# A change to a kernel

A Trainium2 kernel in Tile. Each change is traced through the code before it is run; then its result is given, and at the end why.

## The inputs

From the reference program:

~~~python
D_MODEL = 1024
BATCH = 1
SEQ = 512
DEPTH = 1
F32 = jnp.float32
EPS = 1e-6
MEM_LEN = 256
GRID_W = 64
CONV_W = 3
ML_HEADS = 4
ML_HEAD_DIM = 128
ML_WIDTH = ML_HEADS * ML_HEAD_DIM
ML_CHUNK = 64
NA_HEADS = 8
NA_HEAD_DIM = 64
NA_WIDTH = NA_HEADS * NA_HEAD_DIM
NA_WIN_ROWS_MAX = 8
NA_WIN_COLS = 16
XA_HEADS = 4
XA_HEAD_DIM = 128
XA_WIDTH = XA_HEADS * XA_HEAD_DIM
N_BRANCHES = 3
D_FF = 2816
IN_SPLITS = (ML_WIDTH, ML_WIDTH, ML_WIDTH, ML_WIDTH, 4 * ML_HEADS, 3 * NA_WIDTH, XA_WIDTH, N_BRANCHES * D_MODEL)
IN_WIDTH = sum(IN_SPLITS)
NEG_INIT = -1e30
kernel_name = "hybrid_mlstm_natten_memxattn_block"
_drawn_inputs = setup_inputs
def setup_inputs(seed: int = 0) -> dict:
    key = jax.random.key(seed)
    ks = jax.random.split(key, 24)
    def dense(k, shape, fan_in):
        return jax.random.normal(k, shape, F32) * (fan_in ** -0.5)
    def gain(k, shape):
        return 1.0 + 0.05 * jax.random.normal(k, shape, F32)
    def small(k, shape, scale):
        return scale * jax.random.normal(k, shape, F32)
    L = DEPTH
    return {
        "x": jax.random.normal(ks[0], (BATCH, SEQ, D_MODEL), F32),
        "mem": jax.random.normal(ks[1], (BATCH, MEM_LEN, D_MODEL), F32),
        "mix_norm_g": gain(ks[2], (L, D_MODEL)),
        "w_in": dense(ks[3], (L, D_MODEL, IN_WIDTH), D_MODEL),
        "b_ml_igate": small(ks[4], (L, 2, ML_HEADS), 0.1),
        "b_ml_fgate": jnp.linspace(3.0, 6.0, ML_HEADS, dtype=F32) + small(ks[5], (L, 2, ML_HEADS), 0.1),
        "w_ml_conv": dense(ks[6], (L, CONV_W, 2 * ML_WIDTH), CONV_W),
        "b_ml_conv": small(ks[7], (L, 2 * ML_WIDTH), 0.02),
        "ml_norm_g": gain(ks[8], (L, ML_WIDTH)),
        "na_rpb": small(ks[9], (L, NA_HEADS, 2 * NA_WIN_ROWS_MAX - 1, 2 * NA_WIN_COLS - 1), 0.1),
        "mem_norm_g": gain(ks[10], (L, D_MODEL)),
        "w_mem_kv": dense(ks[11], (L, D_MODEL, 2 * XA_WIDTH), D_MODEL),
        "b_merge_gate": small(ks[12], (L, N_BRANCHES * D_MODEL), 0.02),
        "w_br_ml": dense(ks[13], (L, ML_WIDTH, D_MODEL), ML_WIDTH),
        "w_br_na": dense(ks[14], (L, NA_WIDTH, D_MODEL), NA_WIDTH),
        "w_br_xa": dense(ks[15], (L, XA_WIDTH, D_MODEL), XA_WIDTH),
        "w_out": dense(ks[16], (L, D_MODEL, D_MODEL), D_MODEL),
        "ffn_norm_g": gain(ks[17], (L, D_MODEL)),
        "w_ffn_up": dense(ks[18], (L, D_MODEL, 2 * D_FF), D_MODEL),
        "w_ffn_conv": dense(ks[19], (L, CONV_W, D_FF), CONV_W),
        "b_ffn_conv": small(ks[20], (L, D_FF), 0.02),
        "w_ffn_down": dense(ks[21], (L, D_FF, D_MODEL), D_FF),
        "final_norm_g": gain(ks[22], (D_MODEL,)),
    }
def setup_inputs(seed=0):
    import zlib
    import numpy as np
    out = dict(_drawn_inputs(seed))
    spreads = {}
    factors = {'b_ml_igate': 36.913,
     'b_ml_conv': 8.0,
     'ml_norm_g': 14.486,
     'na_rpb': 26.037,
     'mem_norm_g': 8.0,
     'b_merge_gate': 8.0,
     'b_ffn_conv': 16.286,
     'ffn_norm_g': 4.592}
    for name, (base, spread) in spreads.items():
        noise = np.random.default_rng([zlib.crc32(name.encode()), seed]).standard_normal(out[name].shape)
        drawn = base * np.exp(spread * noise) if base else spread * noise
        out[name] = __import__('jax').numpy.asarray(drawn.astype(out[name].dtype))
    for name, factor in factors.items():
        out[name] = (out[name] * factor).astype(out[name].dtype)
    return out
~~~

## The kernel

This version passes the check below. Parts that the changes do not touch are left out, as marked.

~~~python
import math
from contextlib import ExitStack
import numpy as np
import concourse.bass as bass
import concourse.tile as tile
from concourse import mybir
from concourse.masks import make_identity
from concourse._compat import with_exitstack
F32 = mybir.dt.float32
F32R = mybir.dt.float32r
AF = mybir.ActivationFunctionType
ALU = mybir.AluOpType
AX = mybir.AxisListType
P = 128
S = 512
D = 1024
KT = D // P
NT = S // P
M = 256
DFF = 2816
FT = DFF // P
HF = FT // 2
HB = (HF + 1) // 2
Hf = S // 2
NU = 15
WARM = 14
RM, RB = 0.7, 1.45
RATE = 1.0
EPS = 1e-6
NEG = -1e30
BW = 1088
GAP = 16
HI256 = 48
HWD, HWT = 544, 576
UNIT = 2112
ROWS, GW = 8, 64
CW = (0, 8, 24, 32)
C_ML = (128.0 ** -0.5) / 4.0
XSC = 128.0 ** -0.5
GK = math.sqrt(2.0 / math.pi) * 0.044715
GC = 1.0 / 0.044715
TMC, TMK = (272, 512, 256), (4, 2, 4)
CUTS = ((0, 128, 256, 512, 1024), (0, 1024))
VEC = {}
_o = 0
for _n, _w in (("ffn_g", 8), ("mem_g", 8), ("fin_g", 8), ("mlw", 24), ("mlb", 8),
               ("mgb", 24), ("ffw", 66), ("ffb", 22), ("mlng", 4)):
    VEC[_n] = _o
    _o += _w
NVEC = _o
SUMS = {"nak": 0.5, ("g", 0): 0.75, ("g", 2): 1.0, "out": 0.5, "ua": 0.5}
PRODUCTS = (("B11", "T3"), ("B21", "T1", "T2", "B22", "T4"))
QUARTERS = ("B11", "B12", "B21", "B22")
def block_list():
    L = []
    for i in range(4):
# ... lines 57 to 80 left out
BLOCKS = block_list()
BINDEX = {}
# ... lines 83 to 89 left out
QSIZE = P * 512 * HF
QCUT = (0, P * 512 * 4, P * 512 * 8, QSIZE)
QOFF = {}
# ... lines 93 to 95 left out
WTOTAL = _off
BCOLS = {n: (lambda k: P) for n in ("mlk", "o", "xaq", "memk", "naq", "nak", "g", "out", "ua", "uu")}
# ... lines 98 to 101 left out
def hybrid_block(ctx, tc, xg, xT, memT, wflat, vecs, gbias, nabias, out):
    nc = tc.nc
    V, A, G, PE, SY = nc.vector, nc.scalar, nc.gpsimd, nc.tensor, nc.sync
    cp = ctx.enter_context(tc.tile_pool(name="cp", bufs=1))
    wp = ctx.enter_context(tc.tile_pool(name="wp", bufs=3))
    up = ctx.enter_context(tc.tile_pool(name="up", bufs=NU))
    sp = ctx.enter_context(tc.tile_pool(name="sp", bufs=7))
    tp = ctx.enter_context(tc.tile_pool(name="tp", bufs=2))
    mmp = ctx.enter_context(tc.tile_pool(name="mmp", bufs=4, space=bass.MemoryType.PSUM))
    atp = ctx.enter_context(tc.tile_pool(name="atp", bufs=4, space=bass.MemoryType.PSUM))
    dp = ctx.enter_context(tc.tile_pool(name="dp", bufs=1, space=bass.MemoryType.DRAM))
    uid = [0]
    def nm(s):
        uid[0] += 1
        return f"{s}_{uid[0]}"
    def unit(dt=F32):
        return up.tile([P, UNIT], dt, tag="unit", name=nm("u"))
    def scr(n=512):
        return sp.tile([P, S], F32, tag="scr", name=nm("s"))[:, :n]
    def tiny(n):
        return tp.tile([P, 32], F32, tag="tiny", name=nm("y"), bufs=12)[:, :n]
    def mmps():
        return mmp.tile([P, 512], F32, tag="mm", name=nm("mm"))
    def atps():
        return atp.tile([P, 512], F32, tag="at", name=nm("at"))
    wsum = {(n, c): dp.tile([QCUT[c + 1] - QCUT[c]], F32, name=f"wsum_{n}_{c}") for n in ("T1", "T2", "T3", "T4") for c in range(3)}
    wide = lambda a: a.rearrange("(p n) -> p n", n=1024)
    def quarter(n, c):
        return wide(wsum[n, c] if (n, c) in wsum else wflat[QOFF[n] + QCUT[c]:QOFF[n] + QCUT[c + 1]])
    def sum_steps():
        for d, n, m in (("T3", "B12", "B22"), ("T1", "B11", "B12"), ("T2", "T1", "B22"), ("T4", "T2", "B21")):
            for i in range(6):
                after = yield
                c = i % 3
                mark = G.tensor_copy(tiny(1), after[:, 0:1].bitcast(F32)).ins
                with tc.issue_after(mark):
                    if i < 3:
                        G.dma_start(quarter(d, c), quarter(n, c))
                    else:
                        G.dma_start(quarter(d, c), quarter(m, c), accum_op=ALU.add, max_dma_last_dim=8192)
# ... lines 142 to 144 left out
    def sum_step(rate, ws):
        nsum[0] += rate
        if nsum[0] >= 1:
            nsum[0] -= 1
            try:
                sums.send(ws[0][1])
            except StopIteration:
                pass
    raws, split = {}, {}
    RAW_AHEAD, SPLIT_AHEAD = 3, 1
    st = {"raw": 0, "split": 0}
    def emit_raw(i):
        key, n = BLOCKS[i]
        _, off, _ = BINDEX[key]
        if key[:2] == ("dn", "T4"):
# ... lines 160 to 162 left out
            for j, r in enumerate(raws[i]):
                SY.dma_start(r, src[:, j * S:(j + 1) * S])
            return
        r = wp.tile([P, BW], F32, tag="raw", name=nm("wr"), bufs=3)
# ... lines 167 to 171 left out
        if key[0] == "dn":
            c = key[2] // 2
            src, off = (wsum[key[1], c], off - QCUT[c]) if (key[1], c) in wsum else (wflat, QOFF[key[1]] + off)
        SY.dma_start(r[:, :n], src[off:off + P * n].rearrange("(p n) -> p n", p=P))
    def halves(i):
        n, c = BLOCKS[i][1], BCOLS[BLOCKS[i][0][0]](BLOCKS[i][0])
        k = n // c
        k0 = k if n <= HWD else (k + 1) // 2
        return c, [(0, k0)] + ([(k0, k)] if k0 < k else [])
    lw = []
    def lastw(k):
        if not lw:
            lw.extend(unit(F32R) for _ in range(3))
        q = slice(k % 2 * 1024, k % 2 * 1024 + 512)
        return lw[k // 2][:, q], lw[k // 2][:, q.start + 512:q.stop + 512]
    def emit_split(i):
# ... lines 188 to 191 left out
        for a, b in hs:
# ... lines 193 to 195 left out
            else:
                h = wp.tile([P, HWT], F32R, tag="hi", name=nm("wh"), bufs=4)
                l = wp.tile([P, HWT], F32R, tag="lo", name=nm("wl"), bufs=4)
# ... lines 199 to 206 left out
                st["lo"] = V.tensor_tensor(l[:, u:v], src, h[:, u:v].bitcast(F32), op=ALU.subtract).ins
# ... lines 208 to 211 left out
        i, _, n = BINDEX[key]
# ... lines 213 to 224 left out
    def mm3(ps, lh, ll, rh, rl, start, stop):
        PE.matmul(ps, lh, rh, start=start, stop=False)
        PE.matmul(ps, lh, rl, start=False, stop=False)
        st["mm"] = PE.matmul(ps, ll, rh, start=False, stop=stop).ins
    def split_act(h, l, src, scale=1.0):
        A.activation(h, src, AF.Copy, scale=scale)
        V.scalar_tensor_tensor(l, src, scale, h.bitcast(F32), op0=ALU.mult, op1=ALU.subtract)
    vec = cp.tile([P, NVEC], F32, name="vec")
    gb = cp.tile([P, 16], F32, name="gbf")
    def vcol(name, i):
        o = VEC[name] + i
        return vec[:, o:o + 1]
    xk = []
    def load_x(k):
        if k < KT:
            t = scr()
            SY.dma_start(t, xT[k])
            xk.append(t)
    one = nc.const_aps.tensor(1.0, [P, 256], mybir.dt.bfloat16)
    pw = atps()
    for _ in range(WARM):
        PE.matmul(pw[:, :256], one[:, :P], one, start=True, stop=True)
    xgt = cp.tile([P, KT + S], F32, name="xgt")
# ... lines 248 to 251 left out
    A.dma_start(*w0[0])
    SY.dma_start(xgt[:, :xgc], xg[:P * xgc].rearrange("(p n) -> p n", p=P))
    SY.dma_start(xgt[:, xgc:], xg[P * xgc:].rearrange("(p n) -> p n", p=P))
    A.dma_start(*w0[1])
    SY.dma_start(*w0[2])
    wk = unit()[:, :2 * P]
    koff = BINDEX[("mlk", 0)][1]
    SY.dma_start(wk.rearrange("p (f n) -> p f n", f=2),
                 wflat[koff:koff + 2 * P * D].rearrange("(f p n) -> p f n", f=2, p=P)[:, :, :P])
    load_x(1)
    SY.dma_start(*w0[3])
    load_x(2)
    SY.dma_start(*w1[0])
    load_x(3)
    A.activation(cp.tile([P, 2], F32, name="first"), nc.const_aps.tensor(1.0, [P, 2], F32), AF.Tanh)
    SY.dma_start(vec, vecs)
    cp.tile([P, GAP], F32, name="gap")
    ident = cp.tile([P, P], F32, name="ident")
    make_identity(nc, ident)
    ones = cp.tile([P, P], F32, name="ones")
    G.memset(ones, 1.0)
    onesr = cp.tile([P, P], F32R, name="onesr")
    G.memset(onesr.bitcast(F32), 1.0)
    nhalf = cp.tile([P, 16], F32, name="nhalf")
    G.memset(nhalf, -0.5)
    msk = []
    for d in range(2):
        sgn = 1 if d == 0 else -1
        m = cp.tile([P, P], F32, name=f"msk{d}")
# ... lines 281 to 285 left out
    for i in range(2):
        t = cp.tile([P, 514], F32, name=f"pad{i}")
# ... lines 288 to 290 left out
    mgbh = cp.tile([P, 24], F32, name="mgbh")
    V.tensor_scalar(mgbh, vec[:, VEC["mgb"]:VEC["mgb"] + 24], 0.5, None, op0=ALU.mult)
    ngh = cp.tile([P, 4], F32, name="ngh")
    V.tensor_scalar(ngh, vec[:, VEC["mlng"]:VEC["mlng"] + 4], 0.5, None, op0=ALU.mult)
    def two_parts(acc, ntok):
        h, l = [sp.tile([P, S], F32R, tag="scr", name=nm("s"))[:, :ntok] for _ in range(2)]
        A.activation(h, acc, AF.Copy)
        V.tensor_tensor(l, acc, h.bitcast(F32), op=ALU.subtract)
        return h, l
    def square_sums(parts, ntok):
        ps = atps()
        for i in range(2):
            st["mm"] = PE.matmul(ps[:, :ntok], onesr, parts[i], start=i == 0, stop=i == 1).ins
        return ps
    def rstd_cols(ps, ntok, tag, n=D):
        nt = ntok // P
        v, junk = tiny(nt), scr(P)
        for t in range(nt):
            V.tensor_tensor_reduce(junk, ps[:, t * P:(t + 1) * P], ident, 1.0 / n, 0.0, ALU.mult, ALU.add,
                                   accum_out=v[:, t:t + 1])
        col = cp.tile([P, nt], F32, name=f"rc_{tag}")
        st["pool"] = G.tensor_tensor(col, v, nhalf[:, :nt], op=ALU.pow).ins
        return col
    def rstd_wide(ps, ntok, tag, n=D):
        v, y = scr(ntok), scr(ntok)
        rb = cp.tile([P, ntok], F32, name=f"rb_{tag}", tag=f"rb{ntok}", bufs=1)
        A.activation(v, ps[:, :ntok], AF.Ln, scale=1.0 / n)
        A.activation(y, v, AF.Exp, scale=-0.5)
        V.scalar_tensor_tensor(v, ps[:, :ntok], -0.5 / n, y, op0=ALU.mult, op1=ALU.mult)
        V.tensor_tensor(v, v, y, op=ALU.mult)
        V.scalar_tensor_tensor(rb, v, 1.5, y, op0=ALU.add, op1=ALU.mult)
        return rb
    def row_parts(col, ntok):
        nt = ntok // P
        ch, cl = tp.tile([P, 32], F32R, tag="tiny", name=nm("y"), bufs=12)[:, :nt], tiny(nt)
        A.activation(ch, col, AF.Copy)
        V.tensor_tensor(cl, col, ch.bitcast(F32), op=ALU.subtract)
        dgs = []
        for c in (ch.bitcast(F32), cl):
            dg = sp.tile([P, S], F32R, tag="scr", name=nm("s"))[:, :ntok]
            for t in range(nt):
                V.tensor_scalar(dg[:, t * P:(t + 1) * P], ident, c[:, t:t + 1], None, op0=ALU.mult)
            dgs.append(dg)
        return dgs
    def rstd_row(col, ntok, tag):
        dgs = row_parts(col, ntok)
        pb = atps()
        for n, dg in enumerate(dgs):
            PE.matmul(pb[:, :ntok], onesr, dg, start=n == 0, stop=n == 1)
        rb = cp.tile([P, ntok], F32, name=f"rb_{tag}", tag=f"rb{ntok}", bufs=1)
        A.activation(rb, pb[:, :ntok], AF.Copy)
        return rb
    hx = [unit(F32R) for _ in range(4)]
    XH = [hx[k // 4 * 2][:, (k % 4) * S:(k % 4 + 1) * S] for k in range(KT)]
    XL = [hx[k // 4 * 2 + 1][:, (k % 4) * S:(k % 4 + 1) * S] for k in range(KT)]
    acc = cp.tile([P, S], F32, name="acc_x", tag="acc", bufs=1)
# ... lines 347 to 368 left out
    def x_low(h):
        V.scalar_tensor_tensor(XL[0][:, h], xk[0][:, h], xgt[:, 0:1], XH[0][:, h].bitcast(F32), op0=ALU.mult, op1=ALU.subtract)
    def x_square(k):
        if k == 0:
            A.activation(acc, xk[k], AF.Square)
        else:
            sq = scr()
            A.activation(sq, xk[k], AF.Square)
            V.scalar_tensor_tensor(acc, acc, EPS * D / P if k == 1 else 0.0, sq, op0=ALU.add, op1=ALU.add)
    norm = []
    late = []
    def flush():
        while late:
            late.pop(0)()
    def proj(key, XHs, XLs, n=S, at={}, ps=None):
        ws = weights(key)
        if (key[0], key[1]) in SUMS or key[0] in SUMS:
            sum_step(SUMS.get(key[0]) or SUMS[key[:2]], ws)
        k0 = 0 if ps is None else 1
        if ps is None:
            ps = mmps()
        for k in range(k0, KT):
            mm3(ps[:, :n], ws[k][0], ws[k][1], XHs[k], XLs[k], k == 0, k == KT - 1)
            if k == 1:
                flush()
            if k in at:
                at[k]()
        return ps
# ... lines 397 to 430 left out
    rc, rb = norm
    SY.dma_start(gb, gbias[:16].partition_broadcast(P))
    npad = [0]
    def conv(ps, rbt, w, b, i, n):
        pad = pads[npad[0] % 2]
        npad[0] += 1
        V.tensor_tensor(pad[:, 1:513], ps, rbt, op=ALU.mult)
        t1 = scr()
        A.activation(t1, pad[:, 0:512], AF.Identity, scale=vcol(w, i), bias=vcol(b, i))
        V.scalar_tensor_tensor(t1, pad[:, 1:513], vcol(w, n + i), t1, op0=ALU.mult, op1=ALU.add)
        V.scalar_tensor_tensor(t1, pad[:, 2:514], vcol(w, 2 * n + i), t1, op0=ALU.mult, op1=ALU.add)
        return t1
    def silu2(dst, sl, c):
        th = scr()
        A.activation(th, c, AF.Tanh, scale=0.5)
        V.scalar_tensor_tensor(dst[:, sl], th, 1.0, c, op0=ALU.add, op1=ALU.mult)
# ... lines 447 to 450 left out
        ps = ps_k[f] if f < 2 else proj(("mlk", f), XH, XL)
        silu2(kT, slice(f * S, (f + 1) * S), conv(ps, rb, "mlw", "mlb", 4 + f, 8))
    mh_u, ml_u = unit(F32R), unit(F32R)
    MH = [mh_u[:, k * M:(k + 1) * M] for k in range(KT)]
    ML = [ml_u[:, k * M:(k + 1) * M] for k in range(KT)]
    macc = cp.tile([P, M], F32, name="acc_m")
    def mem_part(kp):
        t = scr()
        SY.dma_start(t.rearrange("p (k m) -> p k m", k=2), memT[:, 2 * kp:2 * kp + 2, :])
        sq = scr()
        A.activation(sq, t, AF.Square)
        for i in range(2):
            k = 2 * kp + i
            split_act(MH[k], ML[k], t[:, i * M:(i + 1) * M], vcol("mem_g", k))
            if k == 0:
                V.scalar_tensor_tensor(macc, sq[:, :M], EPS * D / P, sq[:, M:2 * M], op0=ALU.add, op1=ALU.add)
            elif k > 1:
                V.tensor_tensor(macc, macc, sq[:, i * M:(i + 1) * M], op=ALU.add)
    def turned(x, src, dst, o=0):
        def band(a):
            if a == 0:
                V.transpose(x, src)
            SY.dma_start(dst[:, o + 32 * a:o + 32 * a + 32].rearrange("(b i) j -> i b j", i=32),
                         x[32 * a:32 * a + 32].rearrange("i (b j) -> i b j", j=32))
        return [lambda a=a: band(a) for a in range(4)]
    kt_d = [dp.tile([S, P], F32, name=f"kt_d{f}") for f in range(4)]
    def turn_keys(f):
        with tc.issue_after(st["lo"]):
            for band in turned(tp.tile([P, S], F32, tag="H", name=nm("kx"), bufs=4), kT[:, f * S:(f + 1) * S], kt_d[f]):
                band()
    Gt = cp.tile([P, NT, 16], F32, name="Gt")
# ... lines 482 to 484 left out
    nav_d = dp.tile([S, 1024], F32R, name="nav_d")
    for c in range(3):
# ... lines 487 to 498 left out
        for t in range(NT):
# ... lines 500 to 506 left out
            if c > 0:
                nv = sp.tile([P, S], F32R, tag="scr", name=nm("nv"))[:, :512]
# ... lines 509 to 516 left out
    def load_vwin(hp):
        vw = unit(F32R)
        for b in range(4):
            for hf in range(2):
                i = 2 * b + hf
                for r in range(4):
                    G.dma_start(vw[r * 32:(r + 1) * 32, i * 256:(i + 1) * 256],
                                nav_v[hf, r, CW[b]:CW[b] + 32, hp * 256:(hp + 1) * 256])
        return vw
    ml = {}
    def ml_prep():
# ... lines 528 to 534 left out
        A.activation(e, af, AF.Exp, scale=-1.0)
        r = tiny(32)
        V.tensor_scalar(r, e, 2.0, None, op0=ALU.add)
        V.reciprocal(r, r)
        z = tiny(32)
        V.tensor_tensor(z, e, r, op=ALU.mult)
        z2 = tiny(32)
        V.tensor_tensor(z2, z, z, op=ALU.mult)
# ... lines 543 to 546 left out
        V.scalar_tensor_tensor(p, p, 1.0, z, op0=ALU.add, op1=ALU.mult)
        mn = tiny(32)
        V.tensor_scalar(mn, f, 0.0, None, op0=ALU.min)
        lf = cp.tile([P, 32], F32, name="lf")
        V.scalar_tensor_tensor(lf, p, -2.0, mn, op0=ALU.mult, op1=ALU.add)
        yield
        lfc = cp.tile([P, NT, 100], F32, name="lfc")
# ... lines 554 to 558 left out
        pl = atps()
# ... lines 560 to 567 left out
        on = tp.tile([P, 2 * M], F32, tag="nab", name=nm("on"))
# ... lines 569 to 573 left out
        cu = tp.tile([P, 2 * M], F32, tag="nab", name=nm("cu"))
# ... lines 575 to 581 left out
        rd = dp.tile([2, 4, S], F32, name="rd")
# ... lines 583 to 593 left out
        em = cp.tile([P, NT, 36], F32, name="em")
        mc = cp.tile([P, NT, 36], F32, name="mc")
# ... lines 596 to 598 left out
        def spread():
# ... lines 600 to 603 left out
            tot = cp.tile([P, 4, 2, 4], F32, name="tot")
            V.tensor_copy(tot.rearrange("p t d h -> p (t d h)"), pt[:, :32])
            mh = cp.tile([P, 4, 2, 4], F32, name="mh")
            V.tensor_copy(mh.rearrange("p t d h -> p (t d h)"), pt[:, 64:96])
            V.tensor_tensor(tot, tot, mh, op=ALU.subtract)
            bi = cp.tile([P, 2, 4, 4], F32, name="bi")
            rq = cp.tile([P, 2, 4, 4], F32, name="rq")
            ex = cp.tile([P, 72], F32, name="ex")
# ... lines 612 to 624 left out
    def ml_all():
        yield from ml_prep()
        rd, em = ml["rd"], ml["em"]
        def load_R(h):
            R = []
            for d in range(2):
                t = tp.tile([P, S], F32, tag="R", name=nm("R"), bufs=4)
                SY.dma_start(t, rd[d, h].partition_broadcast(P))
                R.append(t)
            return R
        def mask(R):
            for d in range(2):
                with tc.issue_after(st["dve"]):
                    rv = R[d].rearrange("p (j c) -> p j c", j=4)
                    V.tensor_tensor(rv, rv, msk[1 - d].unsqueeze(1).to_broadcast([P, 4, P]), op=ALU.add)
        def operands(h):
            u = unit()
            kt = u[:, 774:774 + S]
            SY.dma_start(kt.rearrange("p (j c) -> p j c", j=NT), kt_d[h].rearrange("(j p) c -> p j c", p=P))
            w = [u[:, 387 * d:387 * d + 387].rearrange("p (c e) -> p c e", c=3) for d in range(2)]
            def weigh():
                for d in range(2):
                    st["dve"] = V.tensor_tensor(w[d], va[:, d:d + 3, h, 0:129],
                                                ml["wt"][:, d, d:d + 3, h:h + 1].to_broadcast([P, 3, 129]), op=ALU.mult).ins
            late.append(weigh)
            return kt, w
# ... lines 651 to 667 left out
        ring = [t[:, 2 * i:2 * i + 2, :] for t in [tp.tile([P, 4, P], F32, tag="E", name=nm("E")) for _ in range(2)] for i in range(2)]
        nblock = [0]
        def scores(h, J, R, ops, H):
            w = ops[1]
            rq = ml["rq"]
            js, hs = slice(J * P, (J + 1) * P), slice(h * S + J * P, h * S + (J + 1) * P)
            E = ring[nblock[0] % 4]
            nblock[0] += 1
            ps = atps()
            ds = [d for d in range(2) if 0 <= J - 1 + 2 * d < NT]
            f, l = ds[0], ds[-1] + 1
            PE.matmul(ps[:, 260:388], qT[:, hs], kT[:, hs], start=True, stop=True)
            for d in ds:
                PE.matmul(ps[:, 130 * d:130 * d + 129], qT[:, hs], w[d][:, J - 1 + d, :129], start=True, stop=True)
            for d in range(2):
                with tc.issue_after(st["act"]):
                    A.activation(E[:, d, :], R[d][:, js], AF.Exp, bias=rq[:, d, J, h:h + 1])
            pd = ps[:, 128:259:130] if l - f == 2 else ps[:, 128 + 130 * f:129 + 130 * f]
            i = 12 * f + (J - 1 + f) * 4 + h
            e2 = ml["ec"][:, i:i + 17:16] if l - f == 2 else ml["ec"][:, i:i + 1]
            dn, it, rs, rd_ = tiny(2), tiny(2), tiny(2), tiny(2)
            V.tensor_tensor(it[:, f:l], pd, e2, op=ALU.mult)
            for d in range(2):
                V.tensor_tensor_reduce(E[:, d, :], ps[:, 260:388], E[:, d, :], 1.0, it[:, d:d + 1] if d in ds else 0.0,
                                       ALU.mult, ALU.add, accum_out=dn[:, d:d + 1])
            emv = em[:, J, :].rearrange("p (a b) -> p a b", b=4)
            V.scalar_tensor_tensor(rs, dn, -1.0, emv[:, 0:9:8, h], op0=ALU.mult, op1=ALU.max)
            V.tensor_tensor(rs, rs, dn, op=ALU.max)
            V.reciprocal(rs, rs)
            V.tensor_tensor(rd_[:, f:l], rs[:, f:l], e2, op=ALU.mult)
            A.activation(E[:, 0, :], E[:, 0, :], AF.Copy, scale=rs[:, 0:1])
            V.scalar_tensor_tensor(E[:, 0, :], E[:, 1, :], rs[:, 1:2], E[:, 0, :], op0=ALU.mult, op1=ALU.add)
            src = {0: ps[:, 0:P], 1: ps[:, 130:130 + P]}
            A.activation(H[:, js], src[f], AF.Copy, scale=rd_[:, f:f + 1])
            if l - f == 2:
                V.scalar_tensor_tensor(H[:, js], src[1], rd_[:, 1:2], H[:, js], op0=ALU.mult, op1=ALU.add)
            return E
        def turn_E(E):
            ps = atps()
            PE.transpose(ps[:, :P], E[:, 0, :], ident)
            A.activation(E[:, 1, :], ps[:, :P], AF.Copy)
        def values(h, J, E, H, ss):
            js = slice(J * P, (J + 1) * P)
            ps = atps()
            PE.matmul(ps[:, :P], E[:, 1, :], va[:, J, h, 0:128], start=True, stop=True)
            V.tensor_tensor(H[:, js], H[:, js], ps[:, :P], op=ALU.add)
            sq = scr(128)
            A.activation(sq, H[:, js], AF.Square, accum_out=ss[:, J:J + 1])
        def normalise(H, ss):
            v = tiny(4)
            V.tensor_scalar(v, ss, 1.0 / 128.0, EPS, op0=ALU.mult, op1=ALU.add)
            rs = tiny(4)
            G.tensor_tensor(rs, v, nhalf[:, :4], op=ALU.pow)
            for J in range(NT):
                js = slice(J * P, (J + 1) * P)
                A.activation(H[:, js], H[:, js], AF.Copy, scale=rs[:, J:J + 1])
        def turn_y(h, H):
            x = tp.tile([P, S], F32, tag="H", name=nm("yx"), bufs=4)
            V.transpose(x, H)
            yv = y_d[h].rearrange("(b i) (J a j) -> a i J b j", i=32, a=4, j=32)
            def bands(*aa):
                for a in aa:
                    SY.dma_start(yv[a], x[32 * a:32 * a + 32].rearrange("i (J b j) -> i J b j", J=4, b=4))
            return bands
        def fetch_y(h):
            t = scr()
            SY.dma_start(t, y_d[h])
            return t
        def emit_y(h, H, pt=None):
            if pt is None:
                pt = atps()
                for J in range(NT):
                    js = slice(J * P, (J + 1) * P)
                    PE.transpose(pt[:, js], H[:, js], ident)
            y = scr()
            A.activation(y, pt, AF.Copy, scale=ngh[:, h:h + 1])
            V.scalar_tensor_tensor(y, so[0][:, h * S:(h + 1) * S], 1.0, y, op0=ALU.add, op1=ALU.mult)
            hs = slice(h * S, (h + 1) * S)
            if not yml:
                yml.extend([unit(F32R), unit(F32R)])
            split_act(yml[0][:, hs], yml[1][:, hs], y)
        y_d = [dp.tile([P, S], F32, name=f"y_d{h}") for h in range(3)]
        pipe, clock = [], [0]
        waiting = {}
        def due():
            clock[0] += 1
            for fn in waiting.pop(clock[0], ()):
                fn()
        def at(n, fn):
            waiting.setdefault(clock[0] + n, []).append(fn)
        def finish_head(h, H, ss):
            normalise(H, ss)
            if h == 3:
                at(2, lambda: emit_y(3, H))
                return
            box = {}
            at(1, lambda: (box.update(b=turn_y(h, H)), box["b"](0, 1)))
            at(2, lambda: box["b"](2, 3))
            at(4, lambda: box.update(t=fetch_y(h)))
            at(5, lambda: emit_y(h, None, box["t"]))
        def block(h, J, R, ops, H, ss):
            E = scores(h, J, R, ops, H)
            at(2, lambda: turn_E(E))
            at(3, lambda: (values(h, J, E, H, ss), finish_head(h, H, ss) if J == 3 else None))
        R, ops = load_R(0), operands(0)
        yield
        yield
        for h in range(4):
            due()
            states(h, *ops)
            mask(R)
            yield
            H = tp.tile([P, S], F32, tag="H", name=nm("H"), bufs=4)
            ss = tiny(4)
            for J in range(NT):
                due()
                block(h, J, R, ops, H, ss)
                if J == 3 and h < 3:
                    R, ops = load_R(h + 1), operands(h + 1)
                yield
        while waiting:
            due()
            yield
    def na_all(nq, nk, vw0, yh, yl):
        QZ = [[tp.tile([P, S], F32R, tag="H", name=nm("QZ"), bufs=4) for _ in range(2)] for _ in range(2)]
# ... lines 793 to 795 left out
        def prep(hp):
            qn = nq[:, hp * S:(hp + 1) * S]
            kn = nk[:, hp * S:(hp + 1) * S]
            QL = QZ[hp % 2]
            QS, KS = [], []
            for e in range(2):
                own, oth = slice(64 * e, 64 * e + 64), slice(64 - 64 * e, 128 - 64 * e)
                q2 = tp.tile([P, S], F32R, tag="R", name=nm("QS"), bufs=4)
                k2 = tp.tile([P, S], F32R, tag="R", name=nm("KS"), bufs=4)
                A.activation(q2[own], qn[own], AF.Copy)
                A.activation(k2[own], kn[own], AF.Copy)
                A.activation(q2[oth], qn[own], AF.Copy)
                V.tensor_tensor(k2[oth], kn[own], k2[own].bitcast(F32), op=ALU.subtract)
                V.tensor_tensor(QL[e][own], qn[own], q2[own].bitcast(F32), op=ALU.subtract)
                QS.append(q2)
                KS.append(k2.rearrange("p (r w) -> p r w", r=ROWS))
            return QS, KS, QL
        def bias_tile(i):
            bt = tp.tile([P, 2 * M], F32, tag="nab", name=nm("nab"))
            SY.dma_start(bt, nabias[i // 2, i % 2])
            return bt
        def scores(i, ops, bt):
            QS, KS, QL = ops
            e, bp = (i // 2) % 2, i % 2
            ps = atps()
            sm = scr()
            mx = tiny(2)
            for j in range(2):
                b = 2 * bp + j
                bs = slice(b * P, (b + 1) * P)
                ks = KS[e][:, :, CW[b]:CW[b] + 32]
                PE.matmul(ps[:, j * M:(j + 1) * M], QS[e][:, bs], ks, start=True, stop=False)
                PE.matmul(ps[:, j * M:(j + 1) * M], QL[e][:, bs], ks, start=False, stop=True)
            smv = sm.rearrange("p (a b) -> p a b", a=2)
            for j in range(2):
                js = slice(j * M, (j + 1) * M)
                V.tensor_tensor_reduce(smv[:, j, :], ps[:, js], bt[:, js], 1.0, 2.0 * NEG, ALU.add, ALU.max,
                                       accum_out=mx[:, j:j + 1])
            V.tensor_scalar(mx, mx, -1.0, None, op0=ALU.mult)
            su = tiny(2)
            for j in range(2):
                A.activation(smv[:, j, :], smv[:, j, :], AF.Exp, bias=mx[:, j:j + 1], accum_out=su[:, j:j + 1])
            V.reciprocal(su, su)
            for j in range(2):
                A.activation(smv[:, j, :], smv[:, j, :], AF.Copy, scale=su[:, j:j + 1])
            return sm
        def transposes(i, sm):
            pt = atps()
            for j in range(4):
                PE.transpose(pt[:, j * P:(j + 1) * P], sm[:, j * P:(j + 1) * P], ident)
            pp = []
            for bl in range(2):
                w = tp.tile([P, 4, P], F32R, tag="E", name=nm("w")).rearrange("p a b -> p (a b)")
                wv = w[:, :512].rearrange("p (k x q) -> p k x q", k=2, x=2)
                src = pt[:, bl * 256:(bl + 1) * 256].rearrange("p (k q) -> p k q", k=2)
                A.activation(wv[:, :, 0, :], src, AF.Copy)
                V.tensor_tensor(wv[:, :, 1, :], src, wv[:, :, 0, :].bitcast(F32), op=ALU.subtract)
                pp.append(w)
            return pp
        def values(i, pp, vw):
            e, bp = (i // 2) % 2, i % 2
            py = atps()
            for bl in range(2):
                for hf in range(2):
                    c = (2 * (2 * bp + bl) + hf) * 256 + e * P
                    PE.matmul(py[:, bl * 256:(bl + 1) * 256], vw[:, c:c + P], pp[bl][:, hf * 256:(hf + 1) * 256],
                              start=hf == 0, stop=hf == 1)
            return py
        def store(i, py):
# ... lines 865 to 884 left out
        vws = {0: vw0}
        yield
        for t in range(n + 2):
            if t < n:
                nb = bias_tile(t + 1) if t + 1 < n else None
                sms[t] = scores(t, ops, bt)
                bt = nb
                if t % 4 == 3 and t + 1 < n:
                    ops = prep((t + 1) // 4)
            i = t - 2
            if 0 <= i:
                if i % 4 == 0 and i + 4 < n:
                    vws[i // 4 + 1] = load_vwin(i // 4 + 1)
                store(i, values(i, pts.pop(i), vws[i // 4]))
            i = t - 1
            if 0 <= i < n:
                pts[i] = transposes(i, sms.pop(i))
            yield
    def xa_all(xq, mk, mv, yh, yl):
        rt = lambda: tp.tile([P, S], F32R, tag="R", name=nm("X"), bufs=4)
        vv = lambda a: a.rearrange("p (m c) -> p m c", m=2)
        def prep(h):
            q, k = (rt(), rt()), rt()
            split_act(q[0], q[1], xq[:, h * S:(h + 1) * S])
            k = (k[:, :M], k[:, M:])
            split_act(k[0], k[1], mk[:, h * M:(h + 1) * M])
            return q, k
        def prep_v(h):
            v = rt()
            v = (v[:, :M], v[:, M:])
            split_act(vv(v[0]), vv(v[1]), vv(mv)[:, :, h * P:(h + 1) * P])
            return v
        def scores(tq, q, k):
            ps = atps()
            for i in range(2):
                t = 2 * tq + i
                tsl = slice(t * P, (t + 1) * P)
                mm3(ps[:, i * M:(i + 1) * M], q[0][:, tsl], q[1][:, tsl], k[0], k[1], True, True)
            mx = tiny(2)
            psv = ps.rearrange("p (a b) -> p a b", a=2)
            V.tensor_reduce(mx, psv, axis=AX.X, op=ALU.max, negate=True)
            V.tensor_scalar(mx, mx, XSC, None, op0=ALU.mult)
            sm = scr()
            su = tiny(2)
            for i in range(2):
                A.activation(sm[:, i * M:(i + 1) * M], psv[:, i, :], AF.Exp, scale=XSC, bias=mx[:, i:i + 1],
                             accum_out=su[:, i:i + 1])
            V.reciprocal(su, su)
            for i in range(2):
                V.tensor_scalar(sm[:, i * M:(i + 1) * M], sm[:, i * M:(i + 1) * M], su[:, i:i + 1], None, op0=ALU.mult)
            return sm
        def transposes(tq, sm, pT):
            pt = atps()
            for i in range(2):
                for hf in range(2):
                    PE.transpose(pt[:, (2 * hf + i) * P:(2 * hf + i + 1) * P],
                                 sm[:, i * M + hf * P:i * M + (hf + 1) * P], ident)
            for hf in range(2):
                ms = slice(tq * M, (tq + 1) * M)
                split_act(pT[hf][0][:, ms], pT[hf][1][:, ms], pt[:, hf * M:(hf + 1) * M])
        def values(h, v, pT):
            py = atps()
            for hf in range(2):
                vs = slice(hf * P, (hf + 1) * P)
                mm3(py, v[0][:, vs], v[1][:, vs], pT[hf][0], pT[hf][1], hf == 0, hf == 1)
            hs = slice(h * S, (h + 1) * S)
            split_act(yh[:, hs], yl[:, hs], py)
        q, k = prep(0)
        yield
        prev = None
        for h in range(4):
            sm = [scores(tq, q, k) for tq in range(2)]
            if prev:
                values(h - 1, *prev)
            yield
            v = prep_v(h)
            pT = [[sp.tile([P, S], F32R, tag="scr", name=nm("s"))[:, :S] for _ in range(2)] for _ in range(2)]
            for tq in range(2):
                transposes(tq, sm[tq], pT)
            prev = (v, pT)
            if h < 3:
                q, k = prep(h + 1)
            yield
        values(3, *prev)
        yield
    gens = []
    quota = [0.0]
    def step(n=1):
        quota[0] += n
        while quota[0] >= 1 and gens:
            try:
                next(gens[0])
                quota[0] -= 1
            except StopIteration:
                gens.pop(0)
        if not gens:
            quota[0] = 0.0
    yml = []
    so = []
    gens.append(ml_all())
    xq = unit()
    for f in range(4):
        ps = proj(("xaq", f), XH, XL, at={3: lambda: step(RB / 2)})
        V.tensor_tensor(xq[:, f * S:(f + 1) * S], ps, rb, op=ALU.mult)
        mem_part(f)
        step(RB / 2)
    for f in range(4):
        ps = proj(("o", f), XH, XL, at={3: lambda: step(RB / 2)})
        t = scr()
        V.tensor_tensor(t, ps, rb, op=ALU.mult)
        if f == 0:
            so.append(unit())
        A.activation(so[0][:, f * S:(f + 1) * S], t, AF.Tanh, scale=0.5)
        if f == 0:
            msum = two_parts(macc, M)
        if f == 1:
            with tc.issue_after(st["mm"]):
                mps = square_sums(msum, M)
            mrb, mrc = rstd_wide(mps, M, "m"), rstd_cols(mps, M, "m")
        step(RB / 2)
    mkv = unit()
    mk, mv = mkv[:, 0:1024], mkv[:, 1024:2048]
    for f in range(4):
        ps = proj(("memk", f), MH, ML, M)
        V.tensor_tensor(mk[:, f * M:(f + 1) * M], ps[:, :M], mrb, op=ALU.mult)
        step(RM)
    pss = [mmps() for _ in range(2)]
    for i in range(4):
        ws = weights(("memv", i))
        for t in range(2):
            tsl = slice(t * P, (t + 1) * P)
# ... lines 1016 to 1019 left out
    for t in range(2):
        A.activation(mv[:, t * 512:(t + 1) * 512], pss[t], AF.Copy, scale=mrc[:, t:t + 1])
    nq, nk = unit(), unit()
    rv = lambda a: a.rearrange("p (r b c) -> p b r c", r=ROWS, b=4)
    for f in range(4):
        ps = proj(("naq", f), XH, XL, at={3: lambda: step(RB / 2)})
        V.tensor_tensor(nq[:, f * S:(f + 1) * S].rearrange("p (b r c) -> p b r c", r=ROWS, b=4), rv(ps), rv(rb),
                        op=ALU.mult)
        step(RB / 2)
    for f in range(4):
        ps = proj(("nak", f), XH, XL, at={3: lambda: step(RB / 2)})
        V.scalar_tensor_tensor(nk[:, f * S:(f + 1) * S], ps, 0.125, rb, op0=ALU.mult, op1=ALU.mult)
        step(RB / 2)
    mg = []
# ... lines 1034 to 1036 left out
    def drain(names):
        while any(g.__name__ in names for g in gens):
            step(1)
    for br in range(3):
# ... lines 1041 to 1048 left out
        def gate(f, t):
            ps = proj(("g", br, f), XH, XL, at={} if br else {3: lambda: step(RATE / 2)})
            V.tensor_tensor(t, ps, rb, op=ALU.mult)
            A.activation(t, t, AF.Tanh, scale=0.5, bias=mgbh[:, gi * 8 + f:gi * 8 + f + 1])
            step(1 if br else RATE / 2)
            return t
# ... lines 1055 to 1057 left out
        for fp in range(4):
            tg = tgs[2 * fp:2 * fp + 2] if br == 2 else [gate(2 * fp + i, scr()) for i in range(2)]
            drain(tags[br])
            if br == fp == 0:
                gens.append(xa_all(xq, mk, mv, *ys[1]))
                step(1)
            if br == 0 and not mg:
# ... lines 1065 to 1080 left out
    GH = [mhu[k // 4 * 2][:, (k % 4) * S:(k % 4 + 1) * S] for k in range(KT)]
    GL = [mhu[k // 4 * 2 + 1][:, (k % 4) * S:(k % 4 + 1) * S] for k in range(KT)]
    for k in range(KT):
        split_act(GH[k], GL[k], mgv(k), 0.5)
    x2u = [unit(), unit()]
    x2 = [x2u[f // 4][:, (f % 4) * S:(f % 4 + 1) * S] for f in range(KT)]
    h2 = [unit(F32R) for _ in range(4)]
    HH = [h2[k // 4 * 2][:, (k % 4) * S:(k % 4 + 1) * S] for k in range(KT)]
    HL = [h2[k // 4 * 2 + 1][:, (k % 4) * S:(k % 4 + 1) * S] for k in range(KT)]
    acc2 = cp.tile([P, S], F32, name="acc_2", tag="acc", bufs=1)
    xrs = {}
    C = [unit(), unit()]
    c_d = dp.tile([S, D], F32, name="c_d")
    turns = []
    def turn(n):
        for _ in range(n):
            if turns:
                turns.pop(0)()
    def load_residual(f):
        xrs[f] = scr()
        SY.dma_start(xrs[f], xT[f])
    for f in range(KT):
        if f == 0:
# ... lines 1104 to 1106 left out
        ps = proj(("out", f), GH, GL)
        V.tensor_tensor(x2[f], ps, xrs[f], op=ALU.add)
        split_act(HH[f], HL[f], x2[f], vcol("ffn_g", f))
        if f == 0:
            A.activation(acc2, x2[f], AF.Square)
# ... lines 1112 to 1115 left out
        if f > 1:
            turn(1)
        turns += turned(C[f // 4][:, (f % 4) * S:(f % 4 + 1) * S], x2[f], c_d, f * P)
    def cv(t, f):
        o = t % 2 * D + f * S
        return C[t // 2][:, o:o + S]
    def fetch(t):
        SY.dma_start(C[t // 2][:, t % 2 * D:(t % 2 + 1) * D], c_d[t * P:(t + 1) * P, :])
    pieces = [("R", 4), ("H", 4), ("nab", 2), ("E", 1)]
    r0 = [tp.tile([P, S], F32, tag=tag, name=nm("r"), **({} if n < 4 else {"bufs": 4})) for tag, k in pieces for n in [k] for _ in range(k)]
    one_, two_ = slice(0, Hf), slice(Hf, S)
    def parts():
        us = [unit(F32R) for _ in range(3)]
        at = lambda i: us[i // 8][:, i % 8 * Hf:(i % 8 + 1) * Hf]
        return [at(2 * k) for k in range(HF)], [at(2 * k + 1) for k in range(HF)], us
    def product(name, ab, banks, first, hold=0, then={}, ends=None):
        ah, al, _ = ab
        ws = []
# ... lines 1134 to 1150 left out
    def tile_mm(ah, al, w, bank, t, start):
        ts = slice(t * P, (t + 1) * P)
        PE.matmul(bank, ah[:, ts], w[0], start=start, stop=False, skip_group_check=True)
        PE.matmul(bank, ah[:, ts], w[1], start=False, stop=False, skip_group_check=True)
        st["mm"] = PE.matmul(bank, al[:, ts], w[0], start=False, stop=True, skip_group_check=True).ins
    def gather(banks, a, f, op):
        for t in range(2):
            c = cv(2 * a + t, f)
            V.tensor_tensor(c, c, banks[t], op=op)
    sv = cp.tile([P, 3 * NT], F32, name="sv")
    ss = [sv[:, 2 * t:2 * t + 2] for t in range(NT)]
    def squares(src, t, f):
        sq = scr(src.shape[-1])
        return A.activation(sq, src, AF.Square, scale=D ** -0.5, accum_out=ss[t][:, f:f + 1]).ins
    def ready(f, *ts):
        for t in ts:
            squares(cv(t, f), t, f)
    def early(t, f):
        v = sv[:, 2 * NT + t:2 * NT + t + 1]
        V.tensor_scalar(v, ss[t][:, f:f + 1], EPS, None, op0=ALU.add)
        return v
    def power(t, v, f):
        col = tiny(1)
        V.tensor_tensor(col, ss[t][:, f:f + 1], v, op=ALU.add)
        G.tensor_tensor(col, col, nhalf[:, :1], op=ALU.pow)
        return col
    def scaled(t, f, col, dst=None):
        dst = cv(t, f) if dst is None else dst
        V.scalar_tensor_tensor(dst, cv(t, f), col, gfin[:, f * S:(f + 1) * S], op0=ALU.mult, op1=ALU.mult)
    def finish(t, v):
        col = power(t, v, 1)
        for f in range(2):
            scaled(t, f, col)
        SY.dma_start(out[t * P:(t + 1) * P, :], C[t // 2][:, t % 2 * D:(t % 2 + 1) * D])
    def split_half(ab, j, src, eng=V):
        A.activation(ab[0][j], src, AF.Copy)
        eng.tensor_tensor(ab[1][j], src, ab[0][j].bitcast(F32), op=ALU.subtract)
    def slices(ab, src, cols, i0, eng=V):
        d = {}
        for j in range(HF):
            d.setdefault(min(i0 + j // 2, HB - 1), []).append(lambda j=j: split_half(ab, j, src[j][:, cols], eng))
        return d
    def also(d, i, *fs):
        d.setdefault(i, []).extend(fs)
        return d
    for hh in range(2):
# ... lines 1197 to 1202 left out
        for j in range(HF):
# ... lines 1204 to 1218 left out
            else:
                pa = pa1 if f == 1 else proj(("ua", f), HH, HL)
                turn(1 + (f in (7, 8)))
                if f in (KT + 1, KT + 2):
                    fetch(2 * (f - KT - 1))
            cell = {}
            ve = V if j >= HF - 2 else G
            def conved(f=f, pa=pa, cell=cell):
                cell["c"] = conv(pa, rb2, "ffw", "ffb", f, FT)
            def gelu(cell=cell, ve=ve):
                c, sq = cell["c"], scr()
                A.activation(sq, c, AF.Square)
                V.scalar_tensor_tensor(sq, sq, GC, c, op0=ALU.add, op1=ALU.mult)
                A.activation(sq, sq, AF.Tanh, scale=GK)
                V.scalar_tensor_tensor(c, sq, 1.0, c, op0=ALU.add, op1=ALU.mult)
                ve.tensor_tensor(c, c, rb2, op=ALU.mult)
# ... lines 1235 to 1237 left out
            if f > 0:
                pu = pu1 if f == 1 else proj(("uu", f), HH, HL)
                turn(2)
                if f in (KT + 1, KT + 2):
                    fetch(2 * (f - KT - 1) + 1)
# ... lines 1243 to 1265 left out
    def wide_slices(ab, cols):
        def group(u, n):
            view = lambda a: a.rearrange("p (j x s) -> p j x s", x=2, s=Hf)[:, :n]
            hl, src = view(ab[2][u][:, :8 * Hf]), ru[u][:, :n * S].rearrange("p (j s) -> p j s", s=S)[:, :, cols]
            A.activation(hl[:, :, 0, :], src, AF.Copy)
            V.tensor_tensor(hl[:, :, 1, :], src, hl[:, :, 0, :].bitcast(F32), op=ALU.subtract)
        return [lambda u=u: group(u, min(4, HF - 4 * u)) for u in range(3)]
# ... lines 1273 to 1282 left out
    pl = atps()
    pieces = ((pa_[1][:, one_], one_), (pl[:, :Hf], two_))
    def last_residual():
        PE.matmul(pieces[0][0], ident, cv(3, 0)[:, one_], start=False, stop=False, skip_group_check=True)
    def last_half():
        PE.matmul(pieces[1][0], ident, cv(3, 0)[:, two_], start=False, stop=False, skip_group_check=True)
# ... lines 1289 to 1296 left out
    V.tensor_tensor(cv(2, 0), cv(2, 0), pa_[0], op=ALU.add)
# ... lines 1298 to 1306 left out
        A.activation(cv(2, 1), cv(2, 1), AF.Copy, scale=col2)
# ... lines 1308 to 1316 left out
    A.activation(ob, cv(3, 1), AF.Copy, scale=col)
# ... lines 1318 to 1321 left out
def _tiles(a):
    return a.reshape(-1, P, a.shape[1]).transpose(1, 0, 2)
# ... lines 1324 to 1392 left out
    nab = np.empty((8, P, 4, M), rpb.dtype)
# ... lines 1394 to 1406 left out
def kernel(**inputs):
    import concourse.bacc as _bacc
    from concourse.bass_utils import run_bass_kernel_spmd as _run
    inp = {k: np.asarray(v) for k, v in inputs.items()}
    arrays = {k: np.ascontiguousarray(v) for k, v in _layout(inp).items()}
    nc = _bacc.Bacc("TRN2", target_bir_lowering=False, num_devices=1, dynamic_dma_scratch_size=8192)
    args = {k: nc.dram_tensor(k, v.shape, mybir.dt.from_np(v.dtype), kind="ExternalInput").ap() for k, v in arrays.items()}
    out = nc.dram_tensor("out", (S, D), F32, kind="ExternalOutput").ap()
    with tile.TileContext(nc) as tc:
        hybrid_block(tc, out=out, **args)
    r = _run(nc, [arrays], core_ids=[0])
    return r.results[0]["out"].reshape(1, S, D)
~~~

## The check

Each version is built for the chip and then run in the instruction-level simulator with its race detector on. The run must end, and the outputs must be finite and agree with the reference within bounds. A version can fail by a data race, a semaphore race, a deadlock, NaN or inf, wrong values, a read of memory that it has not written, or a refusal by the build. The simulator fills memory that was never written with NaN and refuses most reads of bytes that still belong to an earlier tile. Tile gives a tile its slot at its first write; tiles of one tag take their slots in the order in which the code first writes them, while other ready work may be reordered; a deadlock over slots is found when the kernel is built.

## Change 1, to the kernel above

~~~diff
--- before.py
+++ after.py
@@ -26,6 +26,7 @@
 WARM = 14
 RM, RB = 0.7, 1.45
 RATE = 1.0
+TURNED = 2
 EPS = 1e-6
 NEG = -1e30
 BW = 1088
@@ -914,7 +915,7 @@
             v = (v[:, :M], v[:, M:])
             split_act(vv(v[0]), vv(v[1]), vv(mv)[:, :, h * P:(h + 1) * P])
             return v
-        def scores(tq, q, k):
+        def scores(tq, q, k, turned):
             ps = atps()
             for i in range(2):
                 t = 2 * tq + i
@@ -925,13 +926,14 @@
             V.tensor_reduce(mx, psv, axis=AX.X, op=ALU.max, negate=True)
             V.tensor_scalar(mx, mx, XSC, None, op0=ALU.mult)
             sm = scr()
+            smv = [sm.rearrange("p (b t j) -> p t b j", b=8, t=2)[:, i] if turned else sm[:, i * M:(i + 1) * M] for i in range(2)]
             su = tiny(2)
             for i in range(2):
-                A.activation(sm[:, i * M:(i + 1) * M], psv[:, i, :], AF.Exp, scale=XSC, bias=mx[:, i:i + 1],
+                A.activation(smv[i], psv[:, i, :].rearrange("p (b j) -> p b j", b=8) if turned else psv[:, i, :], AF.Exp, scale=XSC, bias=mx[:, i:i + 1],
                              accum_out=su[:, i:i + 1])
             V.reciprocal(su, su)
             for i in range(2):
-                V.tensor_scalar(sm[:, i * M:(i + 1) * M], sm[:, i * M:(i + 1) * M], su[:, i:i + 1], None, op0=ALU.mult)
+                V.tensor_scalar(smv[i], smv[i], su[:, i:i + 1], None, op0=ALU.mult)
             return sm
         def transposes(tq, sm, pT):
             pt = atps()
@@ -949,23 +951,53 @@
                 mm3(py, v[0][:, vs], v[1][:, vs], pT[hf][0], pT[hf][1], hf == 0, hf == 1)
             hs = slice(h * S, (h + 1) * S)
             split_act(yh[:, hs], yl[:, hs], py)
+        p_d = [dp.tile([2 * P, S], F32, name=f"p_d{h}") for h in range(TURNED)]
+        def turn_p(h, sm):
+            for c in range(2):
+                x = tp.tile([P, 2 * M], F32, tag="nab", name=nm("px"))
+                for tq in range(2):
+                    V.transpose(x.rearrange("p (b q r) -> p b q r", b=4, q=2)[:, :, tq], sm[tq][:, c * M:(c + 1) * M])
+                SY.dma_start(p_d[h][c * P:(c + 1) * P, :], x)
+        def fetch_p(h):
+            dv = p_d[h].rearrange("(c a i) (b t) -> c b i a t", c=2, a=4, b=4)
+            ls = [tp.tile([P, 4, P], F32, tag="E", name=nm("pl")) for _ in range(2)]
+            for c in range(2):
+                for b in range(4):
+                    SY.dma_start(ls[c][32 * b:32 * b + 32], dv[c, b])
+            return [t.rearrange("p a b -> p (a b)") for t in ls]
+        def pairs():
+            return [[sp.tile([P, S], F32R, tag="scr", name=nm("s"))[:, :S] for _ in range(2)] for _ in range(2)]
+        def split_p(ls):
+            pT = pairs()
+            for hf in range(2):
+                split_act(pT[hf][0], pT[hf][1], ls[hf])
+            return pT
         q, k = prep(0)
         yield
-        prev = None
         for h in range(4):
-            sm = [scores(tq, q, k) for tq in range(2)]
-            if prev:
-                values(h - 1, *prev)
+            sm = [scores(tq, q, k, h < TURNED) for tq in range(2)]
+            if h < TURNED:
+                turn_p(h, sm)
+            if h == 3:
+                values(2, v, pT)
             yield
-            v = prep_v(h)
-            pT = [[sp.tile([P, S], F32R, tag="scr", name=nm("s"))[:, :S] for _ in range(2)] for _ in range(2)]
-            for tq in range(2):
-                transposes(tq, sm[tq], pT)
-            prev = (v, pT)
+            if h == 2:
+                p0 = split_p(ls)
+            if h in (1, 2):
+                ls = fetch_p(h - 1)
+            if h >= 2:
+                v, pT = prep_v(h), pairs()
+                for tq in range(2):
+                    transposes(tq, sm[tq], pT)
+            if h == 3:
+                values(0, prep_v(0), p0)
             if h < 3:
                 q, k = prep(h + 1)
             yield
-        values(3, *prev)
+        values(3, v, pT)
+        part = (prep_v(1), split_p(ls))
+        yield
+        values(1, *part)
         yield
     gens = []
     quota = [0.0]
@@ -985,7 +1017,12 @@
     xq = unit()
     for f in range(4):
         ps = proj(("xaq", f), XH, XL, at={3: lambda: step(RB / 2)})
-        V.tensor_tensor(xq[:, f * S:(f + 1) * S], ps, rb, op=ALU.mult)
+        xo = xq[:, f * S:(f + 1) * S]
+        if f < TURNED:
+            turn = lambda r: r.rearrange("p (a t j) -> p t a j", a=4, t=4)
+            V.tensor_tensor(xo.rearrange("p (t a j) -> p t a j", a=4, t=4), turn(ps), turn(rb), op=ALU.mult)
+        else:
+            V.tensor_tensor(xo, ps, rb, op=ALU.mult)
         mem_part(f)
         step(RB / 2)
     for f in range(4):
~~~

### Trace

1. The diff, hunk by hunk.
   - `TURNED = 2` is added as a constant.
   - xa `scores` gains `turned`. For heads 0 and 1 the Exp writes `sm` (tag "scr") through a [P, 8, 32] view, and `tensor_scalar` works in place on that view.
   - New DRAM tiles `p_d0` and `p_d1`, [256, 512]. `turn_p` uses tag "nab", VectorE transposes and a store on SY; `fetch_p` uses two "E" tiles and eight loads; `pairs` takes four "scr" tiles; `split_p` fills a `pairs()`.
   - The head loop is rewritten: heads 0 and 1 go through DRAM, and their `values` calls come late.
   - The `xaq` evacuation permutes columns of `xq` for f = 0 and 1.

2. The `xq` permutation. The output view "(t a j)" and the input view "(a t j)" give xq[128t+32a+j] = token 128a+32t+j. Both operands are [P, 4, 4, 32]; `ps` is the only PSUM input and `rb` lies in SBUF, so VectorE's limit of one PSUM tensor input holds. The local name `turn` is rebound by `def turn(n)` further down, before the printed `turn(1)` calls. Nothing is wrong here.

3. The `sm` layout. `scores(tq)` takes column tile t = 2tq+i, so partition 32a+j is token 128a+32t+j. The view "(b t j)" puts key 32b+j' at column 64b+32i+j'. For i = 0 the columns are 0..31, 64..95 and so on; for i = 1 they are 32..63, 96..127 and so on. The two halves are disjoint and together fill 512. The scaling reads exactly the addresses that it writes, so the partial-overlap hazard of a two-port mode does not arise.

4. Does the round trip give P transposed? In `turn_p`, half c reads columns 256c..256c+255, which are four b of 64. A transpose in 32x32 blocks gives x[32a+j', 128b+64tq+32i+j] = P[token 128a+32t+j, key 128c+32b+j'].
   - The store puts this at row 128c+32a+j'.
   - `fetch_p` with "(c a i) (b t) -> c b i a t" gives ls[c][32b+i, a, s] = row 128c+32a+i, column 128b+s, which is token 128a+s, key 128c+32b+i.
   - First block (a=b=c=0): token s, key i. Last (a=b=3, c=1): token 384+s, key 224+i. Tokens are in natural order, as `values` needs.
   - The transpose's output is [P, 4, 64] and its input [P, 256]. Both stream eight 32-column blocks in the same order. The Trainium skill does not say whether the shapes must match, so this remains a small question.

5. DRAM and the "nab" and "E" slots. `p_d[0]` is stored at h = 0 and read at h = 1, `p_d[1]` at h = 1 and h = 2. Tile tracks the accesses and puts the semaphore wait between the store and the load, which the Trainium skill on DMA requires. Each "nab" tile is released by its own store, so two slots suffice. "E" has two slots: `ls` of head 0 takes both, and `p0 = split_p(ls)` comes before `ls = fetch_p(h - 1)` at h = 2. Those two tags close.

6. Do the "scr" slots suffice? `sp` has `bufs=7`, and `tag="scr"` in `pairs()` carries no override. At h = 2 the xa tiles are first written in this order:
   - sm2_0 and sm2_1, by `scores`.
   - Four tiles of `p0`, by `split_p(ls)`. Live so far: 6.
   - Four tiles of pT2, all first written inside `transposes(0, ...)`, since it loops both `hf` and writes each high and low part.
   
   pT2[0][0] takes the seventh slot. sm2_0 is freed once its four PE transposes have read it, and pT2[0][1] takes that slot. sm2_1 is freed by the PE transposes of tq = 1, which need only another PSUM tile, and pT2[1][0] takes its slot. Now four `p0` and three pT2 tiles are live, 7 of 7. pT2[1][1] has no slot.

7. Can a `p0` tile be released first? Its only reader after `split_act` is `values(0, prep_v(0), p0)`, at h = 3, behind `transposes` of head 3. Reordering might be hoped to bring it forward, so its own slots are checked. Its `py` is an "at" tile of `atp`, `bufs=4`. The xa order in that tag is: pt(2,0), pt(2,1), ps(3,0), ps(3,1), py2, pt(3,0), pt(3,1), py0.
   - pt(2,0) cannot be released: its last `split_act` writes pT2[1][1], which has no slot.
   - pt(2,1) cannot either, since it also has to write its half of pT2[1][1].
   - ps(3,0) and ps(3,1) are read by Exp into sm3, "scr" tiles that come after pT2[1][1] in the tag's order, so they stay.
   
   These fill all four "at" slots, so py2 is never written and py0, later still, cannot be. `p0` is therefore not released before pT2[1][1] gets its slot, and pT2[1][1] gets no slot before `p0` is released. The cycle is closed.

8. Could pT2 release itself? Its reader is `values(2, v, pT)`, and its second half reads pT[1][1], the tile that lacks a slot; py2 also has no "at" slot. pT2[0][0] and pT2[0][1] are read by the first half, which writes py2 first and is blocked with it. No other release exists inside xa. Scratch tiles of the gates only add demand for the seven slots.

9. Was the count sound before the change? The old loop kept one pT of four across the yield plus two new `sm` tiles, 6 in all, and called `values(h - 1, *prev)` before the next four pT tiles. The old code never held two sets of four at once; the new loop does, twice: `p0` with pT2, and `p0` with pT3, since `values(0, ...)` stands after `transposes` of head 3. The constant 7 thus agrees with the passing version and not with this one.

10. Remaining places. Tag "R" at h = 3 holds v2, two q3 and k3; v3 and v0 would take slots freed after the score matmuls, so "R" adds no earlier fault. Head 1's late `split_p(ls)` and `values(1, *part)` hold four tiles while pT3 is consumed first, which fits.

11. Weighing. The index algebra and the DRAM round trip come out right. The only open doubt is the differing shapes given to the transpose. The slot cycle in "scr" rests on printed lines alone: eight tiles that must be live together in seven slots, with no earlier release. It does not depend on timing, and a deadlock over slots is found when the kernel is built. The forecast is a deadlock, ranked above a refusal over the transpose operand.

Verdict before the run: it deadlocks (chance of passing: 5 in 100).

### Result

The version deadlocked.

~~~text
DeadlockException: Deadlock detected!
Tile nab_740_3643 (needed by I-3644, InstDMACopy from kernel.py::816) is waiting for a slot of tag 'nab' of pool 'tp' (bufs=2); all of that tag's slots are held by nab_720_3547, nab_728_3587.
Tile s_648_3197 (needed by I-3206, InstTensorScalarPtr from kernel.py::232) is waiting for a slot of tag 'scr' of pool 'sp' (bufs=7); all of that tag's slots are held by s_638_3173, s_639_3174, s_640_3175, s_641_3176, s_645_3194, s_646_3195, s_647_3196.
Tile at_669_3295 (needed by I-3296, InstMatmult from kernel.py::227) is waiting for a slot of tag 'at' of pool 'atp' (bufs=4); all of that tag's slots are held by at_649_3198, at_650_3207, at_661_3261, at_665_3278.
Tile QS_716_3533 (needed by I-3535, InstActivation from kernel.py::806) is waiting for a slot of tag 'R' of pool 'tp' (bufs=4); all of that tag's slots are held by X_644_3191, X_678_3345, X_685_3370, X_696_3432.
Tile mm_727_3560 (needed by I-3561, InstMatmult from kernel.py::227) is waiting for a slot of tag 'mm' of pool 'mmp' (bufs=4); all of that tag's slots are held by mm_677_3318, mm_694_3396, mm_706_3453, mm_707_3467.
Tile wh_735_3608 (needed by I-3610, InstActivation from kernel.py::207) is waiting for a slot of tag 'hi' of pool 'wp' (bufs=4); all of that tag's slots are held by wh_702_3445, wh_704_3449, wh_723_3552, wh_725_3556.
Tile wl_724_3553 (needed by I-3555, InstTensorTensor from kernel.py::208) is waiting for a slot of tag 'lo' of pool 'wp' (bufs=4); all of that tag's slots are held by wl_656_3226, wl_673_3308, wl_703_3446, wl_705_3450.
Tile wr_734_3606 (needed by I-3607, InstDMACopy from kernel.py::176) is waiting for a slot of tag 'raw' of pool 'wp' (bufs=3); all of that tag's slots are held by wr_688_3383, wr_701_3443, wr_722_3550.
If the tiles on a line above must be live at the same time, raise bufs= for their tag or give some of them another tag.
  line 1452, in kernel: with tile.TileContext(nc) as tc:
~~~

## Trying a fix

Steps 6 to 8 found this fault. In the 'scr' line, s_638 to s_640 with s_645 match four slots for `p0`, s_646 and s_647 two more of pT2, and s_648 the waiting `pT[1][1]`; the four 'at' holders match step 7. Consuming `p0` before pT2 breaks it.

~~~diff
--- before.py
+++ after.py
@@ -983,5 +983,5 @@
             yield
             if h == 2:
-                p0 = split_p(ls)
+                values(0, prep_v(0), split_p(ls))
             if h in (1, 2):
                 ls = fetch_p(h - 1)
@@ -990,6 +990,4 @@
                 for tq in range(2):
                     transposes(tq, sm[tq], pT)
-            if h == 3:
-                values(0, prep_v(0), p0)
             if h < 3:
                 q, k = prep(h + 1)
~~~

Head 0's four parts meet only sm2, six of seven slots, and `values(0, ...)` frees them without needing pT2. Should two gate tiles be live, the transposes of head 2 can free an `sm` tile, since `py` and both `pt` fit in four 'at' slots. Tag "R" holds v2, q3 and k3 at most across the yield. The transpose's differing shapes and the left-out merge lines remain risks, but smaller ones than the closed cycle. Chance of passing: 80 in 100.

The patched version passed the check.

The run confirms that the slot cycle is gone in the build, and that the simulator accepts the result; the patched version was not run on a chip. One correction: "s_638 to s_640 with s_645 match four slots for `p0`" is wrong. Those four are s_638 to s_641, and s_645 to s_647 are three tiles of pT2. The patch cures the fault and keeps the DRAM round trip. It gives up the two yields between head 0's split and its `values`, which now stand ahead of head 2's transposes.

## Why change 1 failed

The rule, from the statement of Tile under "The check", is that tiles of one tag take slots in the order in which the code first writes them. A delayed reader can free a set only if its own output tile comes early enough in its tag. Before the change `values(h - 1, *prev)` stood ahead of the next four parts, so its `py` did not queue behind tiles that waited for them. The patch restores that order for head 0.

On a chip. The build stops while the instructions are being ordered, so no program exists and nothing reaches a chip.

The trace in hindsight. Steps 6 and 7 decided it and hold: four `p0` tiles and three of pT2 in "scr", the low tile waiting, and "at" full.

Step 9's tile count alone would not have decided it. What closes the cycle is that the reader of `p0` is blocked in "at", which step 7 shows.

Step 4's doubt about the transpose's shapes is settled as far as the build and simulator go, since the patched version keeps `turn_p` and passes. The run showed no second fault.

To carry over. When a change keeps a set of tiles alive past another set of the same tag, list the tag's written order and check that the delayed reader can still get its operands and a slot for each tile that it writes, whatever the tag; here the PSUM tag "at" refused it. A count above `bufs` is fatal only if that reader is blocked too.
